# A change to a kernel

A Trainium2 kernel in Tile. Each change is traced through the code before it is run; then its result is given, and at the end why.

## The inputs

From the reference program:

~~~python
D_MODEL = 1024
BATCH = 1
SEQ = 256
DEPTH = 2
BLOCK = 128
EPS = 1e-6
ML_HEADS = 4
ML_HEAD_DIM = 128
ML_WIDTH = ML_HEADS * ML_HEAD_DIM
ML_CONV = 4
SG_GROUPS = 4
SG_GROUP_DIM = 128
SG_WIDTH = SG_GROUPS * SG_GROUP_DIM
FOX_HEADS = 4
FOX_HEAD_DIM = 128
FOX_WIDTH = FOX_HEADS * FOX_HEAD_DIM
DIFF_HEADS = 4
DIFF_QK_DIM = 64
DIFF_V_DIM = 128
DIFF_WIDTH = DIFF_HEADS * DIFF_V_DIM
ROPE_THETA = 500000.0
ROPE_DIMS = DIFF_QK_DIM // 4
D_FF = 2816
N_EXPERTS = 8
TOP_K = 2
D_FF_EXPERT = 3584
EVEN_SPLITS = (ML_WIDTH, ML_WIDTH, ML_WIDTH, ML_WIDTH, 2 * ML_HEADS, SG_WIDTH, SG_WIDTH)
ODD_SPLITS = (FOX_WIDTH, FOX_WIDTH, FOX_WIDTH, FOX_HEADS,
              DIFF_HEADS * 2 * DIFF_QK_DIM, DIFF_HEADS * 2 * DIFF_QK_DIM, DIFF_WIDTH)
EVEN_PROJ = sum(EVEN_SPLITS)
ODD_PROJ = sum(ODD_SPLITS)
kernel_name = "hybrid_mlstm_gmlp_fox_diff_moe"
~~~

The reference program's inputs, by name, type and shape:

~~~text
x: float32 [1, 256, 1024]
even_norm_mix: float32 [1, 1024]
even_w_in: float32 [1, 1024, 3080]
even_ml_conv_w: float32 [1, 4, 1024]
even_ml_conv_b: float32 [1, 1024]
even_ml_gate_b: float32 [1, 2, 4]
even_ml_norm_g: float32 [1, 512]
even_sg_norm_g: float32 [1, 512]
even_sg_w: float32 [1, 4, 128, 128]
even_sg_b: float32 [1, 4, 128]
even_w_out: float32 [1, 1024, 1024]
even_norm_ffn: float32 [1, 1024]
ffn_w_gate_up: float32 [1, 1024, 5632]
ffn_w_down: float32 [1, 2816, 1024]
odd_norm_mix: float32 [1, 1024]
odd_w_in: float32 [1, 1024, 3076]
odd_fox_f_b: float32 [1, 4]
odd_diff_lambda: float32 [1, 4, 64]
odd_diff_norm_g: float32 [1, 128]
odd_w_out: float32 [1, 1024, 1024]
odd_norm_ffn: float32 [1, 1024]
moe_w_router: float32 [1, 1024, 8]
moe_w_gate_up: float32 [1, 8, 1024, 7168]
moe_w_down: float32 [1, 8, 3584, 1024]
final_norm: float32 [1024]
~~~

## The kernel

This version passes the check below. Parts that the changes do not touch are left out, as marked.

~~~python
# ... lines 1 to 5 stand in the diff
from concourse import mybir
from concourse._compat import with_exitstack
import concourse._compat as _compat
def _warn_once_fixed(msg, *args, **kwargs):
    kwargs.pop("level", None)
    pass
_compat.warn_once_per_call_stack = _warn_once_fixed
_compat.log.warn_once_per_call_stack = _warn_once_fixed
try:
    import concourse.bass as _b
# ... lines 16 to 21 left out
I32 = mybir.dt.int32
AF = mybir.ActivationFunctionType
OP = mybir.AluOpType
AX = mybir.AxisListType
PSUM = bass.MemoryType.PSUM
D = 1024
S = 256
H = 4
EPS = 1e-6
DFF = 2816
NE = 8
DFE = 3584
# ... lines 34 to 43 stand in the diff
C_CONVB = 64
C_SGB = 72
C_MLG = 76
C_DNG = 80
# ... lines 48 to 52 left out
N_CONST = 116
@with_exitstack
def body(ctx: ExitStack, tc: tile.TileContext, x_in, cst_in, lam_in, sgg_in, sgw_in, eg_in, fg_in, wr_in, fin_in,
         ew_s, ew_t, ew_o, ff_gu, ff_d, ow_s, ow_t, ow_o, moe_gu, moe_d, out):
    nc = tc.nc
    PE, ACT, DVE, POOL, SP = nc.tensor, nc.scalar, nc.vector, nc.gpsimd, nc.sync
    const = ctx.enter_context(tc.tile_pool(name="const", bufs=1))
    main = ctx.enter_context(tc.tile_pool(name="main", bufs=1))
# ... lines 61 to 80 stand in the diff
            lo = hl_p.tile([128, 1024], F32R, name="wlo")
            rh = r[:, h * 1024:(h + 1) * 1024]
            ACT.activation(hi, rh, AF.Copy)
            DVE.tensor_sub(lo, rh, hi.bitcast(F32))
            n = 2048 // k
            for i in range(k // 2):
                tiles.append((hi[:, i * n:(i + 1) * n], lo[:, i * n:(i + 1) * n]))
        return tiles
    def mm3(o, a, b, first, last):
        PE.matmul(o, a[0], b[0], start=first, stop=False)
        PE.matmul(o, a[0], b[1], start=False, stop=False)
        PE.matmul(o, a[1], b[0], start=False, stop=last)
# ... lines 93 to 97 left out
    NS = (slice(0, 512), slice(512, 1024))
    cst = const.tile([128, N_CONST], F32, name="cst")
    ACT.dma_start(cst, cst_in)
    x_sb = const.tile([128, 2, D], F32, name="x_sb")
    for t in range(2):
        for n in range(2):
            SP.dma_start(x_sb[:, t, NS[n]], x_in[:, t, NS[n]])
    egr = pre.tile([128, 8, 8], F32, name="egr")
    ACT.dma_start(egr, eg_in)
    ident = const.tile([128, 128], F32, name="ident")
    POOL.memset(ident, 0.0)
    POOL.affine_select(ident, ident, pattern=[[-1, 128]], base=0, channel_multiplier=1,
                       compare_op=OP.not_equal, fill=1.0)
    ones = const.tile([128, 256], F32, name="ones")
    DVE.memset(ones, 1.0)
    mhalf = const.tile([128, 8], F32, name="mhalf")
    DVE.memset(mhalf, -0.5)
# ... lines 115 to 122 stand in the diff
        r = pool.tile([128, w], F32, name=name + "_r")
        POOL.tensor_tensor(r, ms, mhalf[:, :w], op=OP.pow)
        if gain != 1.0:
            r2 = pool.tile([128, w], F32, name=name + "_r2")
            DVE.tensor_scalar(r2, r, gain, None, op0=OP.mult)
            return r2
        return r
    def scale_split(p, g, dst, k0, t):
# ... lines 131 to 138 stand in the diff
            self.hT = (main.tile([128, 8, 256], F32R, name="hTh"), main.tile([128, 8, 256], F32R, name="hTl"))
            self.ss = pre.tile([128, 2, 2], F32, name="nss", bufs=2)
        def half(self, t, n):
            xs = x_sb[:, t, NS[n]]
            p = self.psum.tile([128, 4, 128], F32, name="wk")
# ... lines 144 to 154 stand in the diff
            self.r = rms_scale(pre, s, D, "n", 2)
        def bcast(self):
            p = self.psum.tile([128, 256], F32, name="wk")
            for t in range(2):
                PE.matmul(p[:, TS[t]], self.r[:, t:t + 1].to_broadcast([128, 128]), ident, start=True, stop=True)
            self.rb = pre.tile([128, 256], F32, name="rb")
            ACT.activation(self.rb, p, AF.Copy)
    def split_T(psum, y, dst, k0, t, scale=None):
        p = psum.tile([128, 4, 128], F32, name="wk")
# ... lines 164 to 169 left out
        else:
            scale_split(p, scale, dst, k0, t)
    def proj_tok(hT, src0, src1, psum, t_outer=False):
        acc = [psum.tile([128, 512], F32, name="acc") for _ in range(2)]
        w = []
        for kg, src in enumerate((src0, src1)):
            w += split_block(src, 4)
            if not t_outer:
                for t in range(2):
                    for k in range(4 * kg, 4 * kg + 4):
                        mm3(acc[t], cols(hT, k, TS[t]), w[k], k == 0, k == 7)
        if t_outer:
            for t in range(2):
# ... lines 183 to 191 stand in the diff
                    mm3(acc[c], (w[k][0][:, TS[c]], w[k][1][:, TS[c]]), (hT[0][:, k], hT[1][:, k]), k == 0, k == 7)
        return acc
# ... lines 194 to 201 stand in the diff
        return hi, lo
    def gate_proj(gw, hT, psum):
        g = psum.tile([128, 256], F32, name="wk")
        for k in range(8):
            mm3(g, (gw[0][:, k], gw[1][:, k]), (hT[0][:, k], hT[1][:, k]), k == 0, k == 7)
        return g
    def log_sigmoid(pool, z, bias, n):
        az = pool.tile([n, 256], F32, name="lsa")
        ACT.activation(az, z, AF.Abs, bias=bias)
        ACT.activation(az, az, AF.Exp, scale=-1.0)
        ACT.activation(az, az, AF.Ln, bias=1.0)
        lf = pool.tile([n, 256], F32, name="lsf")
        DVE.tensor_scalar(lf, z, bias, 0.0, op0=OP.add, op1=OP.min)
# ... lines 215 to 219 left out
    def out_proj(yT, src, psum, done):
        acc = [[psum.tile([128, 512], F32, name="acc") for _ in range(2)] for _ in range(2)]
        w = split_block(src[0], 2) + split_block(src[1], 2)
        for t in range(2):
            for k in range(4):
                for n in range(2):
                    mm3(acc[t][n], cols(yT, k, TS[t]), (w[k][0][:, NS[n]], w[k][1][:, NS[n]]), k == 0, False)
        w += split_block(src[2], 2) + split_block(src[3], 2)
        for t in range(2):
            for n in range(2):
                for k in range(4, 8):
                    mm3(acc[t][n], cols(yT, k, TS[t]), (w[k][0][:, NS[n]], w[k][1][:, NS[n]]), False, k == 7)
                x_add(acc[t][n], t, n)
# ... lines 233 to 241 stand in the diff
        DVE.tensor_mul(li, gp[0:4], nm.rb[0:4])
        DVE.tensor_scalar(li, li, cst[0:4, C_GI:C_GI + 1], None, op0=OP.add)
        lf = log_sigmoid(pool, gf, cst[0:4, C_GF:C_GF + 1], 4)
        b_r = pool.tile([4, 256], F32, name="b_r")
# ... lines 246 to 251 left out
        for c in range(2):
            DVE.tensor_tensor_scan(b_r[:, TS[c]], ones[:4, :128], lf[:, TS[c]], 0.0, op0=OP.mult, op1=OP.add)
# ... lines 254 to 257 left out
        DVE.tensor_scalar(nM_r, M_r, -1.0, None, op0=OP.mult)
        DVE.tensor_add(fl_r, b_r, M_r)
        ACT.activation(wi_r, M_r[:, 128:], AF.Exp, scale=-1.0, bias=m1)
        ACT.activation(fl_r, fl_r, AF.Exp, scale=-1.0)
        cp = psum.tile([128, 2, 3, 4], F32, name="wk")
        for c in range(2):
            transpose(cp[:, c, 0], a_r[:, TS[c]], 4)
            transpose(cp[:, c, 1], fl_r[:, TS[c]], 4)
            transpose(cp[:, c, 2], wi_r, 4)
        col = pool.tile([128, 2, 3, 4], F32, name="col")
# ... lines 268 to 293 stand in the diff
            DVE.memset(va[t][:, :, 128:129], 1.0)
            ACT.activation(va[t][:, :, 0:128], acc[t].rearrange("p (h d) -> p h d", h=4), AF.Copy,
                           scale=nm.r[:, t:t + 1])
        wT = []
        for c in range(2):
            mp = psum.tile([128, 4, 128], F32, name="wk")
            for h in range(4):
                PE.matmul(mp[:, h], sel[:, h], nM_r[:, TS[c]], start=True, stop=True)
# ... lines 302 to 307 left out
        kp = psum.tile([128, 4, 128], F32, name="wk")
# ... lines 309 to 314 left out
            c_ps = psum.tile([128, 2, 129], F32, name="wk")
# ... lines 316 to 319 left out
        for c in range(2):
            cs = TS[c]
            sp = psum.tile([128, 4, 128], F32, name="wk")
# ... lines 323 to 328 left out
                n_ps = psum.tile([128, 2, 129], F32, name="wk")
# ... lines 330 to 335 left out
                    i_ps = psum.tile([128, 2, 129], F32, name="wk")
                    for h in range(2):
                        PE.matmul(i_ps[:, h], qT(2 * hh + h)[:, cs], CT[:, 2 * hh + h], start=True, stop=True)
                    it = pool.tile([128, 2, 129], F32, name="it")
# ... lines 340 to 350 left out
            ss = pool.tile([128, 4], F32, name="mss")
# ... lines 352 to 357 left out
        POOL.affine_select(sgm, sgm, pattern=[[0, 4], [1, 128]], base=0, channel_multiplier=-1,
                           compare_op=OP.is_ge, fill=0.0)
        sgg = pool.tile([128, 512], F32, name="sgg")
        SP.dma_start(sgg, sgg_in.to_broadcast([128, 512]))
        acc = proj_tok(hT, ew_t[2], ew_t[3], psum)
        mixed = []
        for t in range(2):
            vs = pool.tile([128, 512], F32, name="t512", bufs=4)
            ACT.activation(vs, acc[t], AF.Gelu_apprx_tanh, scale=nm.r[:, t:t + 1])
            ss = pool.tile([128, 1], F32, name="vss", bufs=2)
            ACT.activation(junk(512), vs, AF.Square, accum_out=ss)
            r = rms_scale(pool, ss, 512, "v", 1)
            vn = pool.tile([128, 512], F32, name="t512", bufs=4)
            DVE.scalar_tensor_tensor(vn, vs, r, sgg, op0=OP.mult, op1=OP.mult)
            mp = psum.tile([128, 4, 128], F32, name="wk")
            for g in range(4):
                PE.matmul(mp[:, g], sgm[:, g], vn[:, g * 128:(g + 1) * 128], start=True, stop=True)
            mx = pool.tile([128, 4, 128], F32, name=f"mx{t}")
# ... lines 376 to 378 left out
        yT = (main.tile([128, 8, 256], F32R, name="yTh"), main.tile([128, 8, 256], F32R, name="yTl"))
        acc = proj_tok(hT, ew_t[4], ew_t[5], psum)
        for t in range(2):
            so = pool.tile([128, 512], F32, name="t512", bufs=4)
            ACT.activation(so, acc[t], AF.Sigmoid, scale=nm.r[:, t:t + 1])
            y = pool.tile([128, 512], F32, name="t512", bufs=4)
# ... lines 385 to 389 left out
        acc = proj_tok(hT, ew_t[6], ew_t[7], psum, t_outer=True)
        for t in range(2):
            u = pool.tile([128, 512], F32, name="t512", bufs=4)
            ACT.activation(u, acc[t], AF.Gelu_apprx_tanh, scale=nm.r[:, t:t + 1])
            y = pool.tile([128, 512], F32, name="t512", bufs=4)
# ... lines 395 to 397 left out
    def ffn(psum, pool, nm, done):
        hT = nm.hT
        acc = None
        NP = DFF // 256
        acts = {}
        def up(p):
            a = (pool.tile([128, 2, 256], F32R, name="ah", bufs=3), pool.tile([128, 2, 256], F32R, name="al", bufs=3))
            for i in range(2):
# ... lines 406 to 412 left out
                at = pool.tile([128, 256], F32, name="at", bufs=2)
# ... lines 414 to 426 left out
        def last_downs(ps):
# ... lines 428 to 431 left out
            for t in range(2):
                for n in range(2):
                    for k in range(len(w)):
                        mm3(acc[t][n], (a[k][0][:, TS[t]], a[k][1][:, TS[t]]), (w[k][0][:, NS[n]], w[k][1][:, NS[n]]),
                            False, k == len(w) - 1)
                    x_add(acc[t][n], t, n)
                    done(t, n)
        for p in range(NP):
            up(p)
            if p == 1:
                acc = [[psum.tile([128, 512], F32, name="acc") for _ in range(2)] for _ in range(2)]
# ... lines 443 to 450 stand in the diff
        SP.dma_start(lam4, lam_in.to_broadcast([128, 256]).rearrange("p (a b) -> p a b", a=4))
        gw = gate_weights(fgr, ((0, 0, 4),))
        gp = gate_proj(gw, hT, psum)
        nm.bcast()
        fz = pool.tile([4, 256], F32, name="fz")
        DVE.tensor_mul(fz, gp[0:4], nm.rb[0:4])
        lf = log_sigmoid(pool, fz, cst[0:4, C_FF:C_FF + 1], 4)
        F_r = pool.tile([4, 256], F32, name="F_r")
        DVE.tensor_tensor_scan(F_r, ones[:4, :], lf, 0.0, op0=OP.mult, op1=OP.add)
        left = pool.tile([36, 4, 256], F32, name="left")
        right = pool.tile([36, 256], F32, name="right")
        DVE.memset(left, 0.0)
        DVE.memset(right, 0.0)
        DVE.memset(right[0:4], 1.0)
        for t in range(2):
# ... lines 466 to 472 stand in the diff
        ls = pool.tile([128, 2], F32, name="ls")
        lscr = pool.tile([128, 64], F32, name="lscr")
        for i in range(2):
            DVE.scalar_tensor_tensor(lscr, lam4[:, 2 * i], 1.0, lam4[:, 2 * i + 1], op0=OP.mult, op1=OP.mult,
# ... lines 477 to 483 stand in the diff
        for i in range(4):
            acc = proj_chan(hT, ow_s[i], psum)
            o = pool.tile([128, 2, 256], F32, name=f"fqk{i}")
            for c in range(2):
                DVE.scalar_tensor_tensor(o[:, c], acc[c], (128.0 ** -0.5 if i < 2 else 1.0), nm.rb,
                                         op0=OP.mult, op1=OP.mult)
            fqk.append(o)
# ... lines 491 to 514 stand in the diff
        for t in range(2):
            nk = 128 * (t + 1)
            for hh in range(2):
                lp = psum.tile([128, 2, 256], F32, name="wk")
                for i in range(2):
                    h = 2 * hh + i
                    PE.matmul(lp[:, i, :nk], qT(h)[:, TS[t]], kT(h)[:, :nk], start=True, stop=False)
                    PE.matmul(lp[:, i, :nk], left[:, h, TS[t]], right[:, :nk], start=False, stop=True)
                pe, rs = softmax_rows(lp, nk, 2)
# ... lines 524 to 539 stand in the diff
                DVE.tensor_mul(pr[:, 3], z[:, :, 0:8], sinb)
                DVE.tensor_sub(z[:, :, 0:8], pr[:, 0], pr[:, 1])
                DVE.tensor_add(z[:, :, 8:16], pr[:, 2], pr[:, 3])
                p = psum.tile([128, 4, 128], F32, name="wk")
                for h in range(4):
                    transpose(p[:, h], z[:, 2 * h:2 * h + 2].rearrange("p m d -> p (m d)"))
                ACT.activation(d[:, :, TS[t]], p, AF.Copy, scale=(0.125 if i == 0 else 1.0))
            dT.append(d)
        dP = {}
        for t in range(2):
            nk = 128 * (t + 1)
            for hh in range(2):
                sm = []
                for j in range(2):
                    js = slice(64 * j, 64 * j + 64)
                    lp = psum.tile([128, 2, 256], F32, name="wk")
                    for i in range(2):
                        h = 2 * hh + i
# ... lines 558 to 576 stand in the diff
        def pv(P, v, t):
            o = psum.tile([128, 4, 128], F32, name="wk")
            for h in range(4):
                for b in range(t + 1):
                    PE.matmul(o[:, h], P[t, h][:, b], v[b][:, h], start=b == 0, stop=b == t)
            return o
# ... lines 583 to 589 stand in the diff
            split_T(psum, y, yT, 0, t)
# ... lines 591 to 603 stand in the diff
            self.psum, self.pool, self.rt, self.n = psum, pool, rt, 0
            wr = rt.tile([128, 8, 8], F32, name="wr")
            POOL.dma_start(wr, wr_in)
            self.gbc = rt.tile([128, D], F32, name="gbc")
            POOL.dma_start(self.gbc, fin_in[0:1].to_broadcast([128, D]))
            self.wg = rt.tile([128, 8, 8], F32, name="wg")
            DVE.tensor_mul(self.wg, wr, cst[:, C_NORM + 24:C_NORM + 32, None].to_broadcast([128, 8, 8]))
            self.low = rt.tile([128, 8, 8], F32, name="low")
            POOL.affine_select(self.low, ones[:, None, :8].to_broadcast([128, 8, 8]), pattern=[[1, 8], [-1, 8]],
                               base=0, channel_multiplier=0, compare_op=OP.is_gt, fill=0.0)
            self.tri = rt.tile([128, 128], F32, name="tri")
            POOL.affine_select(self.tri, ones[:, :128], pattern=[[1, 128]], base=0, channel_multiplier=-1,
                               compare_op=OP.is_gt, fill=0.0)
            self.slots = pool.tile([128, 2, 128], F32, name="slots")
            POOL.iota(self.slots.rearrange("p a b -> p (a b)"), pattern=[[1, 256]], base=0, channel_multiplier=0,
                      allow_small_or_imprecise_dtypes=True)
            self.hh = main.tile([128, 2, D], F32R, name="hTh")
            self.hl = main.tile([128, 2, D], F32R, name="hTl")
# ... lines 622 to 628 stand in the diff
            xs = x_sb[:, t, NS[n]]
            p = psum.tile([128, 4, 128], F32, name="wk")
            for k in range(4):
                transpose(p[:, k], xs[:, k * 128:(k + 1) * 128])
            xT = rt.tile([128, 4, 128], F32, name="xT", bufs=2)
            ACT.activation(xT, p, AF.Copy)
            for k in range(4):
                PE.matmul(self.lp[t], xT[:, k], self.wg[:, 4 * n + k], start=n == 0 and k == 0, stop=n == 1 and k == 3)
            ACT.activation(junk(512), xs, AF.Square, accum_out=self.ss[:, n, t:t + 1])
            h = rt.tile([128, 512], F32, name="rh", bufs=2)
            DVE.tensor_mul(h, xs, self.gbc[:, NS[n]])
            ACT.activation(self.hh[:, t, NS[n]], h, AF.Copy)
            DVE.tensor_sub(self.hl[:, t, NS[n]], h, self.hh[:, t, NS[n]].bitcast(F32))
            self.n += 1
            if self.n == 4:
# ... lines 644 to 650 stand in the diff
            own = lg[:, :, :, None].to_broadcast([128, 2, 8, 8])
            gt = rt.tile([128, 2, 8, 8], F32, name="gt")
            eq = rt.tile([128, 2, 8, 8], F32, name="eq")
            DVE.tensor_tensor(eq, other, own, op=OP.is_equal)
            DVE.tensor_tensor(gt, other, own, op=OP.is_gt)
            DVE.tensor_mul(eq, eq, self.low[:, None].to_broadcast([128, 2, 8, 8]))
# ... lines 657 to 682 stand in the diff
            ACT.activation(lg, lg, AF.Exp)
            DVE.tensor_mul(lg, lg, self.selm)
            sm = rt.tile([128, 2], F32, name="rsm")
            DVE.reduce_sum(sm, lg, axis=AX.X)
# ... lines 687 to 693 stand in the diff
        for i in range(len(steps) + 1):
            if i < len(steps):
                blocks += [(moe_gu[steps[i] + (gu, kg)], 4) for gu in range(2) for kg in range(2)]
# ... lines 697 to 702 stand in the diff
                ready.append(split_block(*blocks.pop(0)))
            return ready.pop(0)
        def gather(ep):
            oh = pool.tile([128, 2, 2, 128], F32R, name="oh")
            for t in range(2):
                for i in range(2):
                    e = 2 * ep + i
                    DVE.tensor_scalar(oh[:, t, i], rt.slots[:, half], rt.pos[:, t, e:e + 1],
                                      rt.selm[:, t, e:e + 1], op0=OP.is_equal, op1=OP.mult)
# ... lines 712 to 717 left out
                    p = psum.tile([128, 2, 256], F32, name="tr")
# ... lines 719 to 732 left out
                p = psum.tile([128, 4, 128], F32, name="tr")
# ... lines 734 to 742 left out
        def gate_up(e, j):
            xt = X[e // 2][0]
            es = TS[e % 2]
            ps = []
            for gu in range(2):
                p = psum.tile([128, 512], F32, name="gu")
                for kg in range(2):
                    w = next_block()
                    for k in range(4):
                        kk = kg * 4 + k
                        mm3(p, cols(xt, kk, es), w[k], kk == 0, kk == 7)
                ps.append(p)
# ... lines 755 to 761 stand in the diff
            for k in range(4):
                transpose(tp[:, k], at[:, k * 128:(k + 1) * 128])
            a = [pool.tile([128, 4, 128], F32R, name=n, bufs=2) for n in ("ah", "al")]
            ACT.activation(a[0], tp, AF.Copy)
            DVE.tensor_sub(a[1], tp, a[0].bitcast(F32))
            ACTS[e, j] = a
        def down(e, j):
            if j == 0:
                Y[e] = [psum.tile([128, 512], F32, name=f"dn{n}") for n in range(2)]
            a = ACTS.pop((e, j))
            last = j == NJ - 1
            for b in range(2):
                w = next_block()
                order = [(k, n) for k in range(2) for n in range(2)]
# ... lines 776 to 782 stand in the diff
                g = G[e][:, 0:1]
                for n in range(2):
                    ACT.activation(y[:, 0, NS[n]], Y[e][n], AF.Copy, scale=g)
                    DVE.scalar_tensor_tensor(y[:, 1, NS[n]], Y[e][n], g, y[:, 0, NS[n]].bitcast(F32),
                                             op0=OP.mult, op1=OP.subtract)
                    for t in range(2):
                        p = psum.tile([128, 512], F32, name="tr")
                        PE.matmul(p, OT[e][:, t], y[:, 0, NS[n]], start=True, stop=False)
# ... lines 791 to 802 stand in the diff
                    ring.extend(held.pop(e // 2, ()))
                if prev is not None:
# ... lines 805 to 857 stand in the diff
def _k8(w):
    n = w.shape[1] // 256
    return w.reshape(8, 128, n, 256).transpose(2, 1, 0, 3).reshape(n, 128, 2048)
def _k2(w):
    n = w.shape[0] // 256
    return w.reshape(n, 2, 128, 1024).transpose(0, 2, 1, 3).reshape(n, 128, 2048)
def _lay(i):
    f = np.float32
    a = {}
    a["x"] = i["x"].reshape(2, 128, D).transpose(1, 0, 2)
    cst = np.zeros((128, N_CONST), f)
# ... lines 869 to 906 left out
def kernel(**inputs):
# ... lines 908 to 913 left out
    for name, a in _lay({k: np.asarray(v) for k, v in inputs.items()}).items():
        a = np.ascontiguousarray(a)
        arrays[f"in_{name}_dram"] = a
        args.append(nc.dram_tensor(f"in_{name}_dram", a.shape, _mybir.dt.from_np(a.dtype), kind="ExternalInput").ap())
    args.append(nc.dram_tensor("out_0_dram", (S, D), _mybir.dt.from_np(np.dtype("float32")),
# ... lines 919 to 923 left out
~~~

## The check

Each version is built for the chip and then run in the instruction-level simulator with its race detector on. The run must end, and the outputs must be finite and agree with the reference within bounds. A version can fail by a data race, a semaphore race, a deadlock, NaN or inf, wrong values, a read of memory that it has not written, or a refusal by the build. The simulator fills memory that was never written with NaN and refuses most reads of bytes that still belong to an earlier tile. Tile gives a tile its slot at its first write; tiles of one tag take their slots in the order in which the code first writes them, while other ready work may be reordered; a deadlock over slots is found when the kernel is built. The race detector takes semaphore waits and drains, with what follows from them, as order. Queue order serves between TensorE's matmuls and transposes, except in the row-tile case below; on another engine it does not order a compute instruction's write after an earlier compute instruction's read, whatever the distance. It also counts as data races, when nothing orders them, two engines on one PSUM bank and 32-partition quadrant, reads included; two matmuls from different row tiles of one tiling mode into one bank and quadrant; and two Pool instructions in which different Q7 cores both read or both write the same 16 partitions, the cores being counted from each operand's start partition. A wait on an engine's compute instruction covers its earlier compute instructions. Most reads of SBUF or PSUM bytes last written under another tensor's name are refused, padding included.

## Change 1, to the kernel above

~~~diff
--- before.py
+++ after.py
@@ -1,5 +1,5 @@
 import math
-from contextlib import ExitStack
+from contextlib import ExitStack, contextmanager, nullcontext
 import numpy as np
 import concourse.bass as bass
 import concourse.tile as tile
@@ -34,10 +34,10 @@
 NJ = DFE // 512
 CAP = 128
 NEG = -1.0e30
-HL_BUFS = 6
-RAW_BUFS = 4
+HL_BUFS = 5
+RAW_BUFS = 5
+SLOTS = (3, 3, 2)
 LOOKAHEAD = 2
-RAW2_BUFS = 7
 LAMBDA_INIT = 0.8 - 0.6 * math.exp(-0.3 * 1)
 C_NORM = 0
 C_CONVW = 32
@@ -61,20 +61,39 @@
     hl_p = ctx.enter_context(tc.tile_pool(name="hl", bufs=HL_BUFS))
     raw_p = ctx.enter_context(tc.tile_pool(name="raw", bufs=1))
     pre_stack = ctx.enter_context(ExitStack())
-    pre = pre_stack.enter_context(tc.tile_pool(name="pre", bufs=1))
+    pre = pre_stack.enter_context(tc.tile_pool(name="pre", bufs=1, side="right"))
     ring = [(raw_p, f"raw{i}") for i in range(RAW_BUFS)]
+    def more_slots(n):
+        p = ctx.enter_context(tc.tile_pool(name=f"raw_{len(ring)}", bufs=1, reuse_waits="tile"))
+        ring.extend((p, f"raw{len(ring)}") for _ in range(n))
     def take(shape, dt, keep=False):
         p, name = slot = ring.pop(0)
         if not keep:
             ring.append(slot)
         r = p.tile(shape, dt, name=name)
         return (r, slot) if keep else r
-    def load_block(src):
+    def load_block(src, parts):
         r = take([128, 2048], F32)
-        SP.dma_start(r, src)
+        n = 2048 // parts
+        for i in range(0, 2048, n):
+            SP.dma_start(r[:, i:i + n], src[:, i:i + n])
         return r
-    def split_block(src, k):
-        r = load_block(src)
+    def split_cols(src):
+        r = take([128, 2048], F32).rearrange("p (k n) -> p k n", k=2)
+        out_ = []
+        for n in range(2):
+            SP.dma_start(r[:, :, NS[n]], src.rearrange("p (k n) -> p k n", k=2)[:, :, NS[n]])
+        for n in range(2):
+            hi = hl_p.tile([128, 2, 512], F32R, name="whi")
+            lo = hl_p.tile([128, 2, 512], F32R, name="wlo")
+            ACT.activation(hi, r[:, :, NS[n]], AF.Copy)
+            DVE.tensor_sub(lo, r[:, :, NS[n]], hi.bitcast(F32))
+            out_.append([(hi[:, k], lo[:, k]) for k in range(2)])
+        return out_
+    def split_block(src, k, parts=1):
+        if k == 0:
+            return split_cols(src)
+        r = load_block(src, parts)
         tiles = []
         for h in range(2):
             hi = hl_p.tile([128, 1024], F32R, name="whi")
@@ -115,8 +134,8 @@
     sel = pre.tile([4, 4, 128], F32, name="sel")
     POOL.affine_select(sel, ones[:4, None, :128].to_broadcast([4, 4, 128]), pattern=[[-1, 4], [0, 128]], base=0,
                        channel_multiplier=1, compare_op=OP.is_equal, fill=0.0)
-    def junk(n=D):
-        return const.tile([128, D], BF16, name="junk")[:, :n]
+    def junk(n):
+        return const.tile([128, 512], BF16, name="junk")[:, :n]
     def rms_scale(pool, ss, n, name, w, gain=1.0):
         ms = pool.tile([128, w], F32, name=name + "_ms")
         DVE.tensor_scalar(ms, ss, 1.0 / n, EPS, op0=OP.mult, op1=OP.add)
@@ -131,8 +150,13 @@
         f = pre.tile([128, 4, 128], F32, name="ssplit", bufs=2)
         DVE.tensor_mul(f, p, g[:, :, None].to_broadcast([128, 4, 128]))
         hi, lo = (d[:, k0:k0 + 4, TS[t]] for d in dst)
-        ACT.activation(hi, f, AF.Copy)
-        DVE.tensor_sub(lo, f, hi.bitcast(F32))
+        return ACT.activation(hi, f, AF.Copy), DVE.tensor_sub(lo, f, hi.bitcast(F32))
+    @contextmanager
+    def behind(*instructions):
+        with ExitStack() as st:
+            for i in instructions:
+                st.enter_context(tc.issue_after(i.ins))
+            yield
     class Norm:
         def __init__(self, psum, idx):
             self.psum, self.idx, self.n = psum, idx, 0
@@ -144,11 +168,12 @@
             for k in range(4):
                 transpose(p[:, k], xs[:, k * 128:(k + 1) * 128])
             c0 = C_NORM + 8 * self.idx + 4 * n
-            scale_split(p, cst[:, c0:c0 + 4], self.hT, 4 * n, t)
+            self.last = scale_split(p, cst[:, c0:c0 + 4], self.hT, 4 * n, t)
             ACT.activation(junk(512), xs, AF.Square, accum_out=self.ss[:, n, t:t + 1])
             self.n += 1
             if self.n == 4:
-                self.scales()
+                with behind(*self.last):
+                    self.scales()
         def scales(self):
             s = pre.tile([128, 2], F32, name="nsum", bufs=2)
             DVE.tensor_add(s, self.ss[:, 0], self.ss[:, 1])
@@ -183,9 +208,9 @@
                 for k in range(8):
                     mm3(acc[t], cols(hT, k, TS[t]), w[k], k == 0, k == 7)
         return acc
-    def proj_chan(hT, src, psum, tag="acc"):
+    def proj_chan(hT, src, psum, tag="acc", parts=1):
         acc = [psum.tile([128, 256], F32, name=tag) for _ in range(2)]
-        w = split_block(src, 8)
+        w = split_block(src, 8, parts)
         for h in range(2):
             for c in range(2):
                 for k in range(4 * h, 4 * h + 4):
@@ -194,8 +219,8 @@
     def gate_weights(raw, groups):
         hi = hl_p.tile([128, 1024], F32R, name="whi").rearrange("p (k n) -> p k n", k=8)
         lo = hl_p.tile([128, 1024], F32R, name="wlo").rearrange("p (k n) -> p k n", k=8)
-        ACT.activation(hi, ones[:, None, :128].to_broadcast([128, 8, 128]), AF.Copy, scale=0.0)
-        ACT.activation(lo, ones[:, None, :128].to_broadcast([128, 8, 128]), AF.Copy, scale=0.0)
+        POOL.memset(hi.bitcast(F32), 0.0)
+        POOL.memset(lo.bitcast(F32), 0.0)
         for a, b, n in groups:
             ACT.activation(hi[:, :, b:b + n], raw[:, :, a:a + n], AF.Copy)
             DVE.tensor_sub(lo[:, :, b:b + n], raw[:, :, a:a + n], hi[:, :, b:b + n].bitcast(F32))
@@ -233,9 +258,31 @@
                 done(t, n)
     def even_mixer(psum, pool, nm):
         hT = nm.hT
-        gw = gate_weights(egr, ((0, 0, 4), (4, 32, 4)))
-        gp = gate_proj(gw, hT, psum)
-        nm.bcast()
+        qk = []
+        for i in range(4):
+            with behind(*nm.last):
+                acc = proj_chan(hT, ew_s[i], psum, parts=2 if i == 0 else 1)
+            if i == 0:
+                nm.bcast()
+            zr = pool.tile([128, 2, 256], F32, name="zr", bufs=2)
+            cv = pool.tile([128, 2, 256], F32, name="cv", bufs=2)
+            for c in range(2):
+                ct = 2 * i + c
+                w = [cst[:, C_CONVW + 4 * ct + j:C_CONVW + 4 * ct + j + 1] for j in range(4)]
+                DVE.tensor_mul(zr[:, c], acc[c], nm.rb)
+                DVE.tensor_scalar(cv[:, c], zr[:, c], w[3], cst[:, C_CONVB + ct:C_CONVB + ct + 1],
+                                  op0=OP.mult, op1=OP.add)
+                for j in (2, 1, 0):
+                    s = 3 - j
+                    DVE.scalar_tensor_tensor(cv[:, c, s:], zr[:, c, :256 - s], w[j], cv[:, c, s:],
+                                             op0=OP.mult, op1=OP.add)
+            o = pool.tile([128, 2, 256], F32, name=f"qk{i}")
+            ACT.activation(o, cv, AF.Silu)
+            qk.append(o)
+            if i == 0:
+                gp = gate_proj(gate_weights(egr, ((0, 0, 4), (4, 32, 4))), hT, psum)
+        qT = lambda h: qk[h // 2][:, h % 2]
+        kT = lambda h: qk[2 + h // 2][:, h % 2]
         gf = pool.tile([4, 256], F32, name="gf")
         DVE.tensor_mul(gf, gp[32:36], nm.rb[32:36])
         li = pool.tile([4, 256], F32, name="li")
@@ -268,26 +315,6 @@
         DVE.tensor_copy(col, cp)
         wq = pool.tile([128, 4], F32, name="wq")
         DVE.tensor_scalar(wq, col[:, 1, 2], 128.0 ** -0.5, None, op0=OP.mult)
-        qk = []
-        for i in range(4):
-            acc = proj_chan(hT, ew_s[i], psum)
-            zr = pool.tile([128, 2, 256], F32, name="zr", bufs=2)
-            cv = pool.tile([128, 2, 256], F32, name="cv", bufs=2)
-            for c in range(2):
-                ct = 2 * i + c
-                w = [cst[:, C_CONVW + 4 * ct + j:C_CONVW + 4 * ct + j + 1] for j in range(4)]
-                DVE.tensor_mul(zr[:, c], acc[c], nm.rb)
-                DVE.tensor_scalar(cv[:, c], zr[:, c], w[3], cst[:, C_CONVB + ct:C_CONVB + ct + 1],
-                                  op0=OP.mult, op1=OP.add)
-                for j in (2, 1, 0):
-                    s = 3 - j
-                    DVE.scalar_tensor_tensor(cv[:, c, s:], zr[:, c, :256 - s], w[j], cv[:, c, s:],
-                                             op0=OP.mult, op1=OP.add)
-            o = pool.tile([128, 2, 256], F32, name=f"qk{i}")
-            ACT.activation(o, cv, AF.Silu)
-            qk.append(o)
-        qT = lambda h: qk[h // 2][:, h % 2]
-        kT = lambda h: qk[2 + h // 2][:, h % 2]
         va = [pool.tile([128, 4, 129], F32, name=f"va{t}") for t in range(2)]
         acc = proj_tok(hT, ew_t[0], ew_t[1], psum)
         for t in range(2):
@@ -443,8 +470,11 @@
             if 1 <= p < NP - 1:
                 down(p - 1)
         last_downs((NP - 2, NP - 1))
-    def odd_mixer(psum, pool, nm):
+    def odd_mixer(psum, nm, release):
         hT = nm.hT
+        stack = [ExitStack() for _ in range(3)]
+        late, mid, pool = (st.enter_context(tc.tile_pool(name=n, bufs=1, side="right"))
+                           for st, n in zip(stack, ("odd_late", "odd_mid", "odd_early")))
         fgr = pool.tile([128, 8, 4], F32, name="fgr")
         SP.dma_start(fgr, fg_in)
         lam4 = pool.tile([128, 4, 64], F32, name="lam4")
@@ -466,7 +496,7 @@
             POOL.tensor_copy(left[32:36, :, TS[t]], sel)
             DVE.tensor_mul(left[0:4, :, TS[t]], F_r[:, None, TS[t]].to_broadcast([4, 4, 128]), sel)
         DVE.tensor_scalar(right[32:36], F_r, -1.0, None, op0=OP.mult)
-        mb = pool.tile([128, 256], F32, name="mb")
+        mb = mid.tile([128, 256], F32, name="mb")
         DVE.memset(mb, 0.0)
         POOL.affine_select(mb[:, 128:], mb[:, 128:], pattern=[[-1, 128]], base=0, channel_multiplier=1,
                            compare_op=OP.is_ge, fill=NEG)
@@ -477,7 +507,7 @@
                                      accum_out=ls[:, i:i + 1])
         le = pool.tile([128, 2], F32, name="le")
         ACT.activation(le, ls, AF.Exp)
-        nlam = pool.tile([128, 1], F32, name="nlam")
+        nlam = late.tile([128, 1], F32, name="nlam")
         DVE.tensor_sub(nlam, le[:, 1:2], le[:, 0:1])
         DVE.tensor_scalar(nlam, nlam, -LAMBDA_INIT, None, op0=OP.add)
         fqk = []
@@ -491,24 +521,24 @@
         qT = lambda h: fqk[h // 2][:, h % 2]
         kT = lambda h: fqk[2 + h // 2][:, h % 2]
         def softmax_rows(lp, nk, n):
-            lg = pool.tile([128, n, 256], F32, name="lg", bufs=3)
-            mx = pool.tile([128, n], F32, name="mx", bufs=2)
-            nm_ = pool.tile([128, n], F32, name="nm", bufs=2)
-            sm = pool.tile([128, n], F32, name="sm", bufs=3)
+            lg = mid.tile([128, n, 256], F32, name="lg", bufs=3)
+            mx = mid.tile([128, n], F32, name="mx", bufs=2)
+            nm_ = mid.tile([128, n], F32, name="nm", bufs=2)
+            sm = mid.tile([128, n], F32, name="sm", bufs=3)
             for i in range(n):
                 DVE.tensor_tensor_reduce(out=lg[:, i, :nk], in0=lp[:, i, :nk], in1=mb[:, 256 - nk:], op0=OP.add,
                                          op1=OP.max, scale=1.0, scalar=-3.0e38, accum_out=mx[:, i:i + 1])
             DVE.tensor_scalar(nm_, mx, -1.0, None, op0=OP.mult)
             for i in range(n):
                 ACT.activation(lg[:, i, :nk], lg[:, i, :nk], AF.Exp, bias=nm_[:, i:i + 1], accum_out=sm[:, i:i + 1])
-            rs = pool.tile([128, n], F32, name="rs", bufs=8)
+            rs = late.tile([128, n], F32, name="rs", bufs=8)
             DVE.reciprocal(rs, sm)
             return lg, rs
         def transpose_P(pe, nb, name):
             p = psum.tile([128, 2, 128], F32, name="wk")
             for b in range(nb):
                 transpose(p[:, b], pe[:, b * 128:(b + 1) * 128])
-            o = pool.tile([128, nb, 128], F32, name=name)
+            o = late.tile([128, nb, 128], F32, name=name)
             ACT.activation(o, p[:, :nb], AF.Copy)
             return o
         foxP, foxR = {}, {}
@@ -524,16 +554,18 @@
                 foxR[t, hh] = rs
                 for i in range(2):
                     foxP[t, 2 * hh + i] = transpose_P(pe[:, i], t + 1, f"fP{t}{2 * hh + i}")
+        stack[2].close()
+        release(0)
         dT = []
         for i in range(2):
             acc = proj_tok(hT, ow_t[2 * i], ow_t[2 * i + 1], psum)
-            d = pool.tile([128, 4, 256], F32, name=f"dT{i}")
+            d = mid.tile([128, 4, 256], F32, name=f"dT{i}")
             for t in range(2):
-                z = pool.tile([128, 8, 64], F32, name="dz", bufs=2)
+                z = mid.tile([128, 8, 64], F32, name="dz", bufs=2)
                 ACT.activation(z, acc[t].rearrange("p (m d) -> p m d", m=8), AF.Copy, scale=nm.r[:, t:t + 1])
                 cosb = cst[:, None, C_COS + 8 * t:C_COS + 8 * t + 8].to_broadcast([128, 8, 8])
                 sinb = cst[:, None, C_SIN + 8 * t:C_SIN + 8 * t + 8].to_broadcast([128, 8, 8])
-                pr = pool.tile([128, 4, 8, 8], F32, name="pr", bufs=2)
+                pr = mid.tile([128, 4, 8, 8], F32, name="pr", bufs=2)
                 DVE.tensor_mul(pr[:, 0], z[:, :, 0:8], cosb)
                 DVE.tensor_mul(pr[:, 1], z[:, :, 8:16], sinb)
                 DVE.tensor_mul(pr[:, 2], z[:, :, 8:16], cosb)
@@ -558,19 +590,21 @@
                         PE.matmul(lp[:, i, :nk], dT[0][js, h, TS[t]], dT[1][js, h, :nk], start=True, stop=True)
                     sm.append(softmax_rows(lp, nk, 2))
                 (pe0, rs0), (pe1, rs1) = sm
-                r1 = pool.tile([128, 2], F32, name="r1", bufs=2)
+                r1 = mid.tile([128, 2], F32, name="r1", bufs=2)
                 DVE.tensor_scalar(r1, rs1, nlam, None, op0=OP.mult)
                 for i in range(2):
                     pd = pe0[:, i, :nk]
                     DVE.tensor_scalar(pd, pd, rs0[:, i:i + 1], None, op0=OP.mult)
                     DVE.scalar_tensor_tensor(pd, pe1[:, i, :nk], r1[:, i:i + 1], pd, op0=OP.mult, op1=OP.add)
                     dP[t, 2 * hh + i] = transpose_P(pe0[:, i], t + 1, f"dP{t}{2 * hh + i}")
+        stack[1].close()
+        release(1)
         yT = (main.tile([128, 8, 256], F32R, name="yTh"), main.tile([128, 8, 256], F32R, name="yTl"))
         def values(i, name, t_outer):
             acc = proj_tok(hT, ow_t[2 * i], ow_t[2 * i + 1], psum, t_outer)
             v = []
             for t in range(2):
-                vt = pool.tile([128, 4, 128], F32, name=f"{name}{t}")
+                vt = late.tile([128, 4, 128], F32, name="val", bufs=3)
                 ACT.activation(vt, acc[t].rearrange("p (h d) -> p h d", h=4), AF.Copy, scale=nm.r[:, t:t + 1])
                 v.append(vt)
             return v
@@ -583,7 +617,7 @@
         v = values(2, "fv", False)
         for t in range(2):
             o = pv(foxP, v, t)
-            y = pool.tile([128, 512], F32, name="t512", bufs=4)
+            y = late.tile([128, 512], F32, name="t512", bufs=3)
             for hh in range(2):
                 DVE.tensor_mul(y[:, hh * 256:(hh + 1) * 256].rearrange("p (h d) -> p h d", h=2), o[:, 2 * hh:2 * hh + 2],
                                foxR[t, hh][:, :, None].to_broadcast([128, 2, 128]))
@@ -591,13 +625,14 @@
         v = values(3, "dv", True)
         for t in range(2):
             o = pv(dP, v, t)
-            ss = pool.tile([128, 4], F32, name="dss", bufs=2)
+            ss = late.tile([128, 4], F32, name="dss", bufs=2)
             for h in range(4):
                 ACT.activation(junk(128), o[:, h], AF.Square, accum_out=ss[:, h:h + 1])
-            r = rms_scale(pool, ss, 128, "d", 4, 1.0 - LAMBDA_INIT)
-            y = pool.tile([128, 512], F32, name="t512", bufs=4)
+            r = rms_scale(late, ss, 128, "d", 4, 1.0 - LAMBDA_INIT)
+            y = late.tile([128, 512], F32, name="t512", bufs=3)
             DVE.tensor_mul(y.rearrange("p (h d) -> p h d", h=4), o, r[:, :, None].to_broadcast([128, 4, 128]))
             split_T(psum, y, yT, 4, t, cst[:, C_DNG:C_DNG + 1].to_broadcast([128, 4]))
+        stack[0].close()
         return yT
     class Router:
         def __init__(self, psum, pool, rt):
@@ -622,7 +657,7 @@
             self.gr = pool.tile([128, 2, 8, 2], F32, name="gr")
             self.selm = pool.tile([128, 2, 8], F32, name="selm")
             self.pos = pool.tile([128, 2, 8], F32, name="pos")
-            self.ss = rt.tile([128, 2, 2], F32, name="rss")
+            self.ss = pool.tile([128, 2, 2], F32, name="rss")
             self.lp = [psum.tile([128, 8], F32, name="acc") for t in range(2)]
         def half(self, t, n):
             rt, psum = self.rt, self.psum
@@ -644,7 +679,7 @@
                 self.route()
         def route(self):
             rt, psum, selm = self.rt, self.psum, self.selm
-            lg = rt.tile([128, 2, 8], F32, name="rlg")
+            lg = self.lg = self.pool.tile([128, 2, 8], F32, name="rlg")
             for t in range(2):
                 DVE.tensor_copy(lg[:, t], self.lp[t])
             other = lg[:, :, None, :].to_broadcast([128, 2, 8, 8])
@@ -657,26 +692,19 @@
             DVE.tensor_add(gt, gt, eq)
             rank = rt.tile([128, 2, 8], F32, name="rank")
             DVE.reduce_sum(rank, gt, axis=AX.X)
-            DVE.tensor_scalar(selm, rank, 1.5, None, op0=OP.is_lt)
-            pp = psum.tile([128, 3, 8], F32, name="wk")
-            PE.matmul(pp[:, 0], self.tri, selm[:, 0], start=True, stop=True)
-            PE.matmul(pp[:, 1], self.tri, selm[:, 1], start=True, stop=False)
+            self.chosen = DVE.tensor_scalar(selm, rank, 1.5, None, op0=OP.is_lt)
+            pp = psum.tile([128, 2, 8], F32, name="wk")
+            PE.matmul(pp, self.tri, selm, start=True, stop=False)
             PE.matmul(pp[:, 1], ones[:, :128], selm[:, 0], start=False, stop=True)
-            PE.matmul(pp[:, 2], ones[:, :128], selm[:, 0], start=True, stop=False)
-            PE.matmul(pp[:, 2], ones[:, :128], selm[:, 1], start=False, stop=True)
-            DVE.tensor_copy(self.pos, pp[:, 0:2])
-            cm = rt.tile([128, 1], F32, name="cm")
-            DVE.reduce_max(cm, pp[:, 2], axis=AX.X)
-            self.cnt = self.pool.tile([128, 1], I32, name="cnt")
-            DVE.tensor_copy(self.cnt, cm)
-        def gates(self):
-            rt, gr = self.rt, self.gr
+            DVE.tensor_copy(self.pos, pp)
+        def gates(self, psum):
+            rt, gr = self.pool, self.gr
             s = rt.tile([128, 2], F32, name="rsum")
             DVE.tensor_add(s, self.ss[:, 0], self.ss[:, 1])
             r = rms_scale(rt, s, D, "r", 2)
-            lg = rt.tile([128, 2, 8], F32, name="rlg2")
+            lg = self.lg
             for t in range(2):
-                DVE.tensor_scalar(lg[:, t], self.lp[t], r[:, t:t + 1], None, op0=OP.mult)
+                DVE.tensor_scalar(lg[:, t], lg[:, t], r[:, t:t + 1], None, op0=OP.mult)
             mx = rt.tile([128, 2], F32, name="rmx")
             DVE.reduce_max(mx, lg, axis=AX.X)
             DVE.tensor_sub(lg, lg, mx[:, :, None].to_broadcast([128, 2, 8]))
@@ -687,7 +715,14 @@
             DVE.reciprocal(sm, sm)
             DVE.tensor_mul(gr[:, :, :, 0], lg, sm[:, :, None].to_broadcast([128, 2, 8]))
             DVE.tensor_copy(gr[:, :, :, 1], r[:, :, None].to_broadcast([128, 2, 8]))
-    def experts(psum, pool, rt, half, hook=None):
+            pp = psum.tile([128, 8], F32, name="tr")
+            for t in range(2):
+                PE.matmul(pp, ones[:, :128], self.selm[:, t], start=t == 0, stop=t == 1)
+            cm = rt.tile([128, 1], F32, name="cm")
+            DVE.reduce_max(cm, pp, axis=AX.X)
+            self.cnt = rt.tile([128, 1], I32, name="cnt")
+            DVE.tensor_copy(self.cnt, cm)
+    def experts(psum, pool, rt, half, first=False):
         X, OT, G, ACTS, Y, held = {}, {}, {}, {}, {}, {}
         steps = [(e, j) for e in range(NE) for j in range(NJ)]
         blocks = []
@@ -697,6 +732,7 @@
             if i:
                 e, j = steps[i - 1]
                 blocks += [(moe_d[e, 2 * j + b], 2) for b in range(2)]
+        blocks[-1] = (blocks[-1][0], 0)
         ready = []
         def next_block():
             while blocks and len(ready) <= LOOKAHEAD:
@@ -755,7 +791,7 @@
             if e % 2 == 0 and j == 0:
                 slot_scales(e // 2)
             r = G[e][:, 1:2]
-            at = pool.tile([128, 512], F32, name="at", bufs=2)
+            at = pool.tile([128, 512], F32, name="at")
             ACT.activation(at, ps[0], AF.Silu, scale=r)
             DVE.scalar_tensor_tensor(at, ps[1], r, at, op0=OP.mult, op1=OP.mult)
             tp = psum.tile([128, 4, 128], F32, name="tr")
@@ -776,7 +812,11 @@
                 if last and b == 1:
                     order = [(k, n) for n in range(2) for k in range(2)]
                 for k, n in order:
-                    mm3(Y[e][n], (a[0][:, 2 * b + k], a[1][:, 2 * b + k]), (w[k][0][:, NS[n]], w[k][1][:, NS[n]]),
+                    if last and e == NE - 1 and b == 1:
+                        wk = w[n][k]
+                    else:
+                        wk = (w[k][0][:, NS[n]], w[k][1][:, NS[n]])
+                    mm3(Y[e][n], (a[0][:, 2 * b + k], a[1][:, 2 * b + k]), wk,
                         j == 0 and b == 0 and k == 0, last and b == 1 and k == 1)
             if last:
                 y = take([128, 2, D], F32R)
@@ -791,12 +831,17 @@
                         PE.matmul(p, OT[e][:, t], y[:, 1, NS[n]], start=False, stop=True)
                         x_add(p, t, n)
         prev = None
+        with behind(rt.chosen) if first else nullcontext():
+            ready.append(split_block(*blocks.pop(0)))
         gather(0)
+        if first:
+            rt.gates(psum)
         for e in range(NE):
             for j in range(NJ):
                 gate_up(e, j)
-                if e == 0 and j == 0 and hook:
-                    hook()
+                if e == NE - 1 and j == NJ - 2 and first:
+                    fin.append(take([128, 2, 1024], F32, keep=True)[0])
+                    tc.keep_in_program_order(SP.dma_start(fin[0][:, 0], fin_in[1:2].to_broadcast([128, D])))
                 if e % 2 == 1 and j == NJ - 3 and e + 1 < NE:
                     gather((e + 1) // 2)
                 if e % 2 == 1 and j == NJ - 1:
@@ -805,53 +850,58 @@
                     down(*prev)
                 prev = (e, j)
         down(*prev)
-    def final_norm(pool, fbc):
+    def final_norm(pool, tmp):
         ss = pool.tile([128, 2, 2], F32, name="fss")
-        for t in range(2):
-            for n in range(2):
-                ACT.activation(junk(512), x_sb[:, t, NS[n]], AF.Square, accum_out=ss[:, n, t:t + 1])
-        s = pool.tile([128, 2], F32, name="fsum")
-        DVE.tensor_add(s, ss[:, 0], ss[:, 1])
-        r = rms_scale(pool, s, D, "f", 2)
-        for t in range(2):
-            for n in range(2):
-                o = pool.tile([128, 512], F32, name=f"a{'hl'[n]}" if t else "at", bufs=2)
-                DVE.scalar_tensor_tensor(o, x_sb[:, t, NS[n]], r[:, t:t + 1], fbc[:, NS[n]], op0=OP.mult, op1=OP.mult)
-                (SP if n else ACT).dma_start(out[t * 128:(t + 1) * 128, NS[n]], o)
+        fbc = tmp[:, 0]
+        xf = [tmp[:, 1, NS[t]] for t in range(2)]
+        for n in range(2):
+            for t in range(2):
+                ACT.activation(junk(512), x_sb[:, t, NS[n]], AF.Square, accum_out=ss[:, t, n:n + 1])
+                if n == 0:
+                    DVE.tensor_mul(xf[t], x_sb[:, t, NS[0]], fbc[:, NS[0]])
+        for t in range(2):
+            s = pool.tile([128, 1], F32, name="fsum", bufs=2)
+            DVE.tensor_add(s, ss[:, t, 0:1], ss[:, t, 1:2])
+            r = rms_scale(pool, s, D, f"f{t}", 1)
+            rows = out[t * 128:(t + 1) * 128]
+            ACT.activation(xf[t], xf[t], AF.Copy, scale=r)
+            ACT.dma_start(rows[:, NS[0]], xf[t])
+            o = pool.tile([128, 512], F32, name="ah", bufs=2)
+            DVE.scalar_tensor_tensor(o, x_sb[:, t, NS[1]], r, fbc[:, NS[1]], op0=OP.mult, op1=OP.mult)
+            SP.dma_start(rows[:, NS[1]], o)
+    def release(stage):
+        more_slots(SLOTS[stage])
     with tc.tile_pool(name="psA", bufs=4, space=PSUM) as psum:
         nm = Norm(psum, 0)
         for t in range(2):
             for n in range(2):
                 nm.half(t, n)
-        with tc.tile_pool(name="even", bufs=1) as pool:
+        with tc.tile_pool(name="even", bufs=1, side="right") as pool:
             yT = even_mixer(psum, pool, nm)
         nm = Norm(psum, 1)
         out_proj(yT, ew_o, psum, nm.half)
-        with tc.tile_pool(name="ffn", bufs=1) as pool:
+        with tc.tile_pool(name="ffn", bufs=1, side="right") as pool:
             nm2 = Norm(psum, 2)
             ffn(psum, pool, nm, nm2.half)
-        with tc.tile_pool(name="odd", bufs=1) as pool:
-            yT = odd_mixer(psum, pool, nm2)
+        yT = odd_mixer(psum, nm2, release)
         pre_stack.close()
-        raw2 = ctx.enter_context(tc.tile_pool(name="raw2", bufs=1))
-        moe = ctx.enter_context(tc.tile_pool(name="moe", bufs=1))
-        with tc.tile_pool(name="rt", bufs=1) as rt_p:
+        moe = ctx.enter_context(tc.tile_pool(name="moe", bufs=1, side="right"))
+        with tc.tile_pool(name="rt", bufs=1, side="right") as rt_p:
             rt = Router(psum, moe, rt_p)
+            release(2)
             out_proj(yT, ow_o, psum, rt.half)
-            rt.gates()
-    ring += [(raw2, f"raw{RAW_BUFS + i}") for i in range(RAW2_BUFS)]
-    psum = ctx.enter_context(tc.tile_pool(name="psB", bufs=1, space=PSUM))
+    psum = ctx.enter_context(tc.tile_pool(name="psB", bufs=1, space=PSUM, reuse_waits="tile"))
     class Ps:
         def tile(self, shape, dt, name):
             return psum.tile(shape, dt, name=name, bufs={"tr": 2, "gu": 4}.get(name, 1))
-    ex = ctx.enter_context(tc.tile_pool(name="ex", bufs=1))
-    fbc = ex.tile([128, D], F32, name="fbc")
-    experts(Ps(), ex, rt, 0, lambda: SP.dma_start(fbc, fin_in[1:2].to_broadcast([128, D])))
-    final_norm(ex, fbc)
+    ex = ctx.enter_context(tc.tile_pool(name="ex", bufs=1, side="right"))
+    fin = []
+    experts(Ps(), ex, rt, 0, True)
+    final_norm(ex, fin[0])
     n_max = nc.values_load(rt.cnt[0:1, 0:1], min_val=0, max_val=S)
     with tc.If(n_max > CAP):
         experts(Ps(), ex, rt, 1)
-        final_norm(ex, fbc)
+        final_norm(ex, fin[0])
 def _k4(w):
     n = w.shape[1] // 512
     return w.reshape(2, 4, 128, n, 512).transpose(3, 0, 2, 1, 4).reshape(n, 2, 128, 2048)
~~~

### Trace

1. The diff, in order.
 - Constants: `HL_BUFS` 6→5, `RAW_BUFS` 4→5, `SLOTS = (3, 3, 2)`.
 - Pools: `pre` goes to the right side, and `more_slots` opens further ring pools.
 - Loading: `load_block` cuts its DMA into parts, and `split_cols` is new.
 - `junk` shrinks to 512. `behind` adds issue-order edges.
 - `gate_weights` zeroes its tiles on Pool.
 - `even_mixer` runs the q/k projections before the gates.
 - `odd_mixer` divides its pool into late, mid and early.
 - `Router`: `pp` goes from three rows to two. `rss`, `rlg` and `cnt` move to the long-lived pool. `gates` runs inside `experts`.
 - `experts`: an early first split, a column-ordered last block, and `at` with one buffer.
 - `final_norm` works in a kept ring slot. `psB` gets `reuse_waits="tile"`.

2. Ring names. `ring.extend((p, f"raw{len(ring)}") for _ in range(n))` evaluates `len(ring)` as each item is appended. At release 0 the ring holds 5 slots, giving raw5, raw6, raw7; then raw8 to raw10; then raw11, raw12. Each pool is new, so names are distinct inside it. Thirteen slots result.

3. Pool nesting. The right side opens pre, odd_late, odd_mid, odd_early. `stack[2]`, `stack[1]`, `stack[0]` close early, mid, late, then `pre_stack.close()`. That is last in, first out. The ring pools grow on the other side. Does a closed tile get used later? `left`, `right`, `fqk`, `lam4` end before `stack[2].close()`. `mb`, `lg`, `dT`, `r1` end with the dP loop. `nlam`, `rs`, `fP`, `dP` are late. `scale_split` needs `pre`, and its last use is inside `odd_mixer`. None outlives its pool.

4. Space, in bytes per partition. const: 464 + 8192 + 512 + 1024 + 32 + 1024 = 11248. main: 32768. hl: 2·5·4096 = 40960. Thirteen ring slots: 106496. Sum 191472 against about 212,800, leaving about 21,300. `rt` has gbc 4096, xT 4096, rh 4096 and about 2.5 KiB of small tiles; moe has slots 1024 and little else. That fits. The later `ex` shows oh 2048, at 2048, ah/al 8192; the rest is left out, but `at` lost a buffer and fbc's 4096 is gone.

5. Space after release 1. Left: 11248 + 32768 + 40960 + 11·8192 = 175088. Late: fP and dP 12288, val 6144, t512 6144, rs 256, small tiles about 200, so about 25030. pre: ssplit 4096, sel 2048, rb 1024, egr 256, small 192, so about 7616. Total about 207734, leaving about 5 KiB. After release 0: 150512 + 25030 + 7616 + mid (mb 1024, lg 6144, dT 8192, dz 4096, pr 2048, small about 350) = about 205010. Both fit on the printed tiles.

6. Does five-deep hl deadlock with `LOOKAHEAD = 2`? `next_block` fills `ready` to 3 blocks, six whi tiles, before the first block's matmuls are traced. Tile 6 needs tile 1's slot. The readers of tile 1 need only tiles 1 and X, and X comes from `gather` evacuations that take no hl slot in the printed lines. Ready work may pass the waiting write, so tile 1 is released. In the middle the same holds: one block's matmuls free two slots. `proj_tok(t_outer=True)` and each half of `out_proj` need four tiles at once, at most five. No cycle.

7. `gate_weights`: `POOL.memset(hi.bitcast(F32), 0.0)` writes SBUF, legal for Pool. ACT and DVE then write the gate columns, and matmuls read all 1024 as F32R. Every byte is written under whi/wlo. Can an F32 write feed an F32R matmul? The zero pattern is exact, so the value is right; whether a builder check wants the producer typed F32R is not shown, and the Trainium skill does not say. This stays a risk.

8. `even_mixer` order. `nm.bcast()` follows the first projection, ahead of `DVE.tensor_mul(zr[:, c], acc[c], nm.rb)`. `gp` is written at i = 0 and read after i = 3; it holds one of four wk banks, and no other wk is needed in trips 1 to 3. `nm.last` is the last hi/lo pair, earlier than everything queued behind it, and nothing in that pair depends on the block. No edge cycle.

9. `val` bufs=3: fv takes slots 0, 1; dv takes 2, then 0 after `pv(foxP, v, 1)`, which is already traced. `rs` bufs=8: four fox tiles stay live, two per diff trip; freed slots 4 to 7 serve trips three and four. t512 with three buffers releases at `split_T`. All proceed.

10. `route`: `PE.matmul(pp, self.tri, selm, start=True, stop=False)` writes 16 columns; the second matmul adds ones·selm[:,0] to `pp[:, 1]` only. The Trainium skill's PSUM page states that a start clears bits over the bank and that a later flagless matmul adds where the bit is set; these columns have just been set. pos row 0 is tri·s0, row 1 is tri·s1 + ones·s0, the old values. The missing stop on row 0 has no hardware effect by that page.

11. `gates`: `lg` holds the raw copy of `lp`, and it is scaled in place after the rank comparisons, a tracked write after reads. `ss`, `gr` and `selm` are in moe, so closing `rt` does not strand them. Its `tr` pair starts and stops normally. gr is written before `slot_scales(0)` at gate_up(0, 0). `gather`'s body is partly left out; the printed one-hot reads only pos, selm and slots. `self.cnt` exists before `values_load`.

12. Last block: `blocks[-1]` is moe_d[7, 13] with k = 0, reached at e = 7, j = 6, b = 1. `split_cols` returns [n][k] pairs of 512 columns, and `wk = w[n][k]` matches. The order there is n outer, so tiles are used as they are made. `j == 0` is false there, so no start is misplaced.

13. `final_norm`: the slot kept at e = 7, j = 5 leaves 12 in the ring less those held. Only `tmp[:, 0]` is loaded; `tmp[:, 1]` is written by `DVE.tensor_mul(xf[t], ...)` for both t before ACT reads it. The product x·f·r is the old one in another order. In the If, fbc survives because its slot never returns, and the rewrite of xf waits for the output DMAs through tile tracking. `ah` is the same 2 KiB size.

14. Forecast: no printed line yields a cycle, a stale read or a wrong value. The riskiest new access is the F32 memset under F32R matmul reads; all its bytes are written under whi/wlo first, and only an unseen build rule would refuse it. Next is the five-deep hl ring, closed by the independence of the first block's matmuls. A pass is expected.

Verdict before the run: it passes the check (chance of passing: 77 in 100).

### Result

The version passed the check.

## Why change 1 passed

A near version was refused by the build:

~~~text
AssertionError: memset: ap has dtype dt.float32r, which MEMSET cannot write (the compiler back end fails NEFF generation with NCC_IXCG864, an ISA check); memset a float32 bitcast of the access pattern instead, ap.bitcast(dt.float32), which fills it with the constant's float32 bits (a float32r matmul truncates the low 12 mantissa bits of whatever the tile holds)
  line 960, in kernel: body(tc, *args)
  line 869, in body: yT = even_mixer(psum, pool, nm)
  line 274, in even_mixer: gp = gate_proj(gate_weights(egr, ((0, 0, 4), (4, 32, 4))), hT, psum)
  line 214, in gate_weights: POOL.memset(hi, 0.0)
~~~

From that version to this one (the hunks that bear on the fault; 14 others are left out):

~~~diff
--- before.py
+++ after.py
@@ -212,6 +220,6 @@
         hi = hl_p.tile([128, 1024], F32R, name="whi").rearrange("p (k n) -> p k n", k=8)
         lo = hl_p.tile([128, 1024], F32R, name="wlo").rearrange("p (k n) -> p k n", k=8)
-        POOL.memset(hi, 0.0)
-        POOL.memset(lo, 0.0)
+        POOL.memset(hi.bitcast(F32), 0.0)
+        POOL.memset(lo.bitcast(F32), 0.0)
         for a, b, n in groups:
             ACT.activation(hi[:, :, b:b + n], raw[:, :, a:a + n], AF.Copy)
~~~

The most fragile new lines are the two Pool memsets in `gate_weights`. The tiles `whi` and `wlo` are allocated as F32R because `mm3` feeds them to matmuls. The near version wrote `POOL.memset(hi, 0.0)`, and the build stopped there: "ap has dtype dt.float32r, which MEMSET cannot write". The deciding rule comes from that message. The passing version writes `POOL.memset(hi.bitcast(F32), 0.0)` and the same for `lo`, so the memset's output has a dtype it can write, over the same bytes of the same tiles.

The value is safe as well. Float32 zero has all bits clear, so the truncation of the low 12 mantissa bits that the message describes changes nothing. Every column is filled under the names `whi` and `wlo` before `ACT.activation` and `DVE.tensor_sub` overwrite the gate columns.

The kernel before change 1 had no such exposure. It zeroed the tiles with `ACT.activation(..., AF.Copy, scale=0.0)`, an activation rather than a MEMSET. The near run stopped inside `even_mixer`, so it says nothing of the ring, pool or final-norm lines. Those are covered only by this version's pass, in the build and in the simulator. On a chip this is not run.

The trace in hindsight. The forecast was right. Step 7 decided it: it picked out `POOL.memset(hi.bitcast(F32), 0.0)`, checked that all 1024 columns are written under the right names, and saw that zero is exact. It left open whether a check "wants the producer typed F32R"; the message shows the opposite for MEMSET, which refuses float32r and asks for the float32 bitcast. The pass settles that doubt and the space sums in steps 4 and 5, which recount to 191472, 207734 and about 205010. One item of step 1 is false: it says that `cnt` moves to the long-lived pool, but the old `route` already allocated it with `self.pool.tile`; only its computation moved, into `gates`. Nothing in the forecast rested on it. Steps 4, 6 and 11 leaned on `gather` or `ex` lines that are left out.

To carry over. When zeroing of a float32r tile moves from an activation copy to a memset, check the dtype of the memset's output: MEMSET cannot write float32r, a float32 bitcast serves, as the message puts it, and the constant's float32 bits must survive the matmul's truncation, as zero does.
